# A change to a kernel

A Trainium2 kernel in Tile. Each change is traced through the code before it is run; then its result is given, and at the end why.

## The inputs

From the reference program:

~~~python
D_MODEL = 1024
BATCH = 1
SEQ = 256
DEPTH = 2
D_MIX = 2 * D_MODEL
D_SSD = D_MIX // 2
SSD_HEAD_DIM = 64
SSD_HEADS = D_SSD // SSD_HEAD_DIM
SSD_GROUPS = 2
SSD_HEADS_PER_GROUP = SSD_HEADS // SSD_GROUPS
SSD_STATE = 128
SSD_CHUNK = 128
CONV_WIDTH = 4
D_CONV = D_SSD + 2 * SSD_GROUPS * SSD_STATE
D_SGU = D_MIX - D_SSD
SGU_HEAD_DIM = 128
SGU_HEADS = D_SGU // SGU_HEAD_DIM
SGU_CHUNK = 128
D_IN_PROJ = D_SSD + D_CONV + SSD_HEADS + 2 * D_SGU
D_FF = 3584
N_EXPERTS = 8
TOP_K = 2
N_DENSE = (DEPTH + 1) // 2
N_MOE = DEPTH // 2
EPS = 1e-6
kernel_name = 'hymba_style_ssd_gmlp_moe_trunk'
_drawn_inputs = setup_inputs
def setup_inputs(seed: int = 0) -> dict:
    key = jax.random.key(seed)
    ks = jax.random.split(key, 24)
    f32 = jnp.float32
    def nrm(k, shape, scale):
        return jax.random.normal(k, shape, f32) * scale
    def gain(k, shape):
        return 1.0 + 0.02 * jax.random.normal(k, shape, f32)
    dt0 = jnp.exp(jax.random.uniform(ks[5], (DEPTH, SSD_HEADS), f32, np.log(1e-3), np.log(1e-1)))
    dt_bias = dt0 + jnp.log(-jnp.expm1(-dt0))
    a_log = jnp.log(jax.random.uniform(ks[6], (DEPTH, SSD_HEADS), f32, 1.0, 16.0))
    return {
        'x': jax.random.normal(ks[0], (BATCH, SEQ, D_MODEL), f32),
        'norm_mix_g': gain(ks[1], (DEPTH, D_MODEL)),
        'w_in': nrm(ks[2], (DEPTH, D_MODEL, D_IN_PROJ), D_MODEL ** -0.5),
        'conv_w': nrm(ks[3], (DEPTH, CONV_WIDTH, D_CONV), CONV_WIDTH ** -0.5),
        'conv_b': nrm(ks[4], (DEPTH, D_CONV), 0.02),
        'dt_bias': dt_bias,
        'a_log': a_log,
        'd_skip': gain(ks[7], (DEPTH, SSD_HEADS)),
        'ssd_norm_g': gain(ks[8], (DEPTH, D_SSD)),
        'sgu_norm_g': gain(ks[9], (DEPTH, D_SGU)),
        'sgu_norm_b': nrm(ks[10], (DEPTH, D_SGU), 0.02),
        'w_spatial': nrm(ks[11], (DEPTH, SGU_HEADS, SGU_CHUNK, SGU_CHUNK), SGU_CHUNK ** -0.5),
        'b_spatial': gain(ks[12], (DEPTH, SGU_HEADS, SGU_CHUNK)),
        'sgu_out_g': gain(ks[13], (DEPTH, D_SGU)),
        'w_out': nrm(ks[14], (DEPTH, D_MIX, D_MODEL), D_MIX ** -0.5),
        'norm_ffn_g': gain(ks[15], (DEPTH, D_MODEL)),
        'ffn_w_gate': nrm(ks[16], (N_DENSE, D_MODEL, D_FF), D_MODEL ** -0.5),
        'ffn_w_up': nrm(ks[17], (N_DENSE, D_MODEL, D_FF), D_MODEL ** -0.5),
        'ffn_w_down': nrm(ks[18], (N_DENSE, D_FF, D_MODEL), D_FF ** -0.5),
        'moe_w_router': nrm(ks[19], (N_MOE, D_MODEL, N_EXPERTS), D_MODEL ** -0.5),
        'moe_w_gate': nrm(ks[20], (N_MOE, N_EXPERTS, D_MODEL, D_FF), D_MODEL ** -0.5),
        'moe_w_up': nrm(ks[21], (N_MOE, N_EXPERTS, D_MODEL, D_FF), D_MODEL ** -0.5),
        'moe_w_down': nrm(ks[22], (N_MOE, N_EXPERTS, D_FF, D_MODEL), D_FF ** -0.5),
        'final_norm_g': gain(ks[23], (D_MODEL,)),
    }
def setup_inputs(seed=0):
    import zlib
    import numpy as np
    out = dict(_drawn_inputs(seed))
    spreads = {}
    factors = {'d_skip': 2.914, 'sgu_norm_g': 4.143, 'sgu_norm_b': 2.927, 'final_norm_g': 2.905}
    for name, (base, spread) in spreads.items():
        noise = np.random.default_rng([zlib.crc32(name.encode()), seed]).standard_normal(out[name].shape)
        drawn = base * np.exp(spread * noise) if base else spread * noise
        out[name] = __import__('jax').numpy.asarray(drawn.astype(out[name].dtype))
    for name, factor in factors.items():
        out[name] = (out[name] * factor).astype(out[name].dtype)
    return out
~~~

## The kernel

This version passes the check below.

~~~python
from contextlib import ExitStack, nullcontext
import concourse.bass as bass
import concourse.tile as tile
from concourse import mybir
from concourse._compat import with_exitstack
F32 = mybir.dt.float32
F32R = mybir.dt.float32r
BF16 = mybir.dt.bfloat16
I32 = mybir.dt.int32
AF = mybir.ActivationFunctionType
ALU = mybir.AluOpType
AX = mybir.AxisListType
PSUM = bass.MemoryType.PSUM
P = 128
T = 256
DM = 1024
DFF = 3584
NE = 8
DEPTH = 2
EPS = 1e-6
RW = 96
SILU = 3
MUL = 1
EV = 3
WARM = 48
PRIO = 400
URGENT = 1500
C_XS = 1024
C_BC = 2048
C_DT = 2560
C_U = 2576
C_V = 3600
class Trunk:
    def __init__(self, ctx, tc, a, out, taps=None):
        self.ctx, self.tc, self.nc, self.a, self.out = ctx, tc, tc.nc, a, out
        self.taps = taps or {}
        ctx_pool = lambda **k: ctx.enter_context(tc.tile_pool(**k))
        self.cp = ctx_pool(name="const", bufs=1)
        self.rp = ctx_pool(name="raw", bufs=1)
        self.wp = ctx_pool(name="split", bufs=1)
        self.ps = ctx_pool(name="psum", bufs=4, space=PSUM)
        self.slots, self.order, self.splits = [], [], []
        self.add_slots(self.rp, "raw", 2)
        self.n = 0
    def name(self, s):
        self.n += 1
        return f"{s}{self.n}"
    def tap(self, key, t):
        if key in self.taps:
            self.nc.gpsimd.dma_start(self.taps[key], t)
    def bank(self, tag="ps"):
        return self.ps.tile([P, 512], F32, tag=tag, name=self.name(tag))
    def constants(self, tp):
        nc, cp = self.nc, self.cp
        d = tp.tile([P, P], I32, name="diff")
        nc.gpsimd.iota(d, pattern=[[1, P]], base=0, channel_multiplier=-1)
        self.ident = cp.tile([P, P], F32, name="ident")
        nc.vector.tensor_scalar(self.ident, d, 0.0, None, op0=ALU.is_equal)
        self.le = cp.tile([P, P], F32, name="le")
        nc.vector.tensor_scalar(self.le, d, 0.0, None, op0=ALU.is_ge)
        self.lt = tp.tile([P, P], F32, name="lt")
        nc.vector.tensor_scalar(self.lt, d, 0.0, None, op0=ALU.is_gt)
        self.gt_r = cp.tile([P, P], F32R, name="gt")
        nc.vector.tensor_scalar(self.gt_r, d, 0.0, None, op0=ALU.is_lt)
        self.ones_r = cp.tile([P, P], F32R, name="ones")
        nc.vector.tensor_scalar(self.ones_r, d, -float(2 * P), None, op0=ALU.is_gt)
        self.gt, self.ones = self.gt_r.bitcast(F32), self.ones_r.bitcast(F32)
        s = tp.tile([P, P], I32, name="sloti")
        nc.gpsimd.iota(s, pattern=[[1, P]], base=1, channel_multiplier=0)
        self.slot = cp.tile([P, P], F32, name="slot")
        nc.vector.tensor_copy(self.slot, s)
        self.pair = cp.tile([48, 16], F32, name="pair")
        nc.vector.tensor_add(self.pair, self.ident[0:48, 0:16], self.ident[0:48, 32:48])
        self.lt_b = cp.tile([P, P], BF16, name="lt_b")
        nc.vector.tensor_copy(self.lt_b, self.lt)
        self.ones_b = cp.tile([P, P], BF16, name="ones_b")
        nc.vector.memset(self.ones_b, 1.0)
        self.eps = cp.tile([P, 1], F32, name="eps")
        nc.vector.memset(self.eps, EPS)
        self.warm(AF.Sqrt, self.eps)
        self.keep_warm(WARM)
    def params(self, tp):
        nc, cp, a = self.nc, self.cp, self.a
        rows = tp.tile([P, 2, P], F32, tag="cb", bufs=2, name="prow")
        nc.vector.memset(rows, 0.0)
        self.col = {}
        r = 0
        for key, k in (("ssd_norm_g", 8), ("sgu_out_g", 8), ("conv_b", 12), ("norm_ffn_g", 8)):
            n = 2 * k
            nc.sync.dma_start(rows[r:r + n, 0, :], a[key].rearrange("l (k p) -> (l k) p", p=P))
            self.col[key] = (0, r, k)
            r += n
        nc.sync.dma_start(rows[0:96, 1, :], a["conv_w"].rearrange("l w (k p) -> (l w k) p", p=P))
        sm = tp.tile([P, 3, 32], F32, tag="cb", bufs=2, name="smallbc")
        for i, key in enumerate(("dt_bias", "a_log", "d_skip")):
            nc.sync.dma_start(sm[:, i, :], a[key].rearrange("l h -> (l h)").partition_broadcast(P))
        return rows, sm
    def columns(self, rows, sm):
        nc, cp = self.nc, self.cp
        self.pcol = cp.tile([P, 2, P], F32, name="pcol")
        b = self.bank("acc")
        for i in range(2):
            nc.tensor.transpose(b[:, i * P:(i + 1) * P], rows[:, i, :], self.ident)
        nc.vector.tensor_copy(self.pcol, b[:, :2 * P].rearrange("p (a b) -> p a b", a=2))
        self.dtb = cp.tile([P, 32], F32, name="dtb")
        nc.vector.tensor_copy(self.dtb, sm[:, 0, :])
        self.ea = cp.tile([P, 32], F32, name="ea")
        nc.scalar.activation(self.ea, sm[:, 1, :], AF.Exp)
        self.dcol = cp.tile([P, 16], F32, name="dcol")
        dv = sm[:, 2, :].rearrange("p (x two) -> p x two", two=2)
        nc.vector.tensor_copy(self.dcol[0:64, :], dv[0:64, :, 0])
        nc.vector.tensor_copy(self.dcol[64:128, :], dv[64:128, :, 1])
    def pc(self, key, l, k):
        _, r, n = self.col[key]
        c = r + l * n + k
        return self.pcol[:, 0, c:c + 1]
    def cw(self, l, w, k):
        c = (l * 4 + w) * 12 + k
        return self.pcol[:, 1, c:c + 1]
    def bcast(self, pool, src, tag="bc", bufs=2, queue=None):
        t = pool.tile([P, DM], F32, tag=tag, bufs=bufs, name=self.name(tag))
        (queue or self.nc.gpsimd).dma_start(t, src.partition_broadcast(P))
        return t
    def next_gain(self, src, queue=None):
        self.gain = self.bcast(self.cp, src, "gain", 1, queue)
    def add_slots(self, pool, tag, n):
        self.slots += [(pool, f"{tag}{i}") for i in range(n)]
    def drop_slots(self, pool):
        self.slots = [s for s in self.slots if s[0] is not pool]
    def wload(self, view, k, c, pieces=1):
        slot = self.slots.pop(0)
        self.slots.append(slot)
        pool, tag = slot
        t = pool.tile([P, 4096], F32, tag=tag, name=self.name("raw"))
        t = t.rearrange("p (k c) -> p k c", k=k)
        for i in range(pieces):
            ks = slice(i * k // pieces, (i + 1) * k // pieces)
            self.nc.sync.dma_start(t[:, ks, :], view[:, ks, :])
        return t
    def load_cols(self, w, c0, pieces=1):
        return self.wload(w[:, c0:c0 + 512].rearrange("(k p) c -> p k c", p=P), 8, 512, pieces)
    def load_rows(self, w, r0, pieces=1):
        return self.wload(w[r0:r0 + 512, :].rearrange("(k p) c -> p k c", p=P), 4, 1024, pieces)
    def split(self, src, shape):
        nc = self.nc
        hi = self.wp.tile([P] + shape, F32R, tag="whi", bufs=4, name=self.name("whi"))
        lo = self.wp.tile([P] + shape, F32R, tag="wlo", bufs=4, name=self.name("wlo"))
        first, second = self.order.pop(0)() if self.order else (None, None)
        with self.tc.high_priority(offset=self.ahead):
            with self.behind(first):
                a = nc.scalar.copy(hi, src)
            with self.behind(second):
                b = nc.vector.tensor_sub(lo, src, hi.bitcast(F32))
        self.splits = self.splits[-3:] + [(a, b)]
        return hi, lo
    def behind(self, ins):
        return nullcontext() if ins is None else self.tc.issue_after(ins.ins)
    def subs_cols(self, raw):
        for j in range(4):
            hi, lo = self.split(raw[:, 2 * j:2 * j + 2, :], [2, 512])
            for kk in range(2):
                yield 2 * j + kk, hi[:, kk, :], lo[:, kk, :]
    def subs_rows(self, raw):
        for k in range(4):
            hi, lo = self.split(raw[:, k, :], [1024])
            yield k, hi, lo
    def mm3(self, out, sh, sl, mh, ml, start, stop, skip=False):
        mm = self.nc.tensor.matmul
        mm(out, sh, mh, start=start, stop=False, skip_group_check=skip)
        mm(out, sh, ml, start=False, stop=False, skip_group_check=skip)
        self.last_mm = mm(out, sl, mh, start=False, stop=stop, skip_group_check=skip)
        return self.last_mm
    def proj_T(self, raw, x, tag="ps"):
        xh, xl = x
        b = [self.bank(tag) for _ in range(2)]
        for k, hi, lo in self.subs_cols(raw):
            for f in range(4):
                self.mm3(b[f // 2][:, (f % 2) * T:(f % 2 + 1) * T],
                         hi[:, f * P:(f + 1) * P], lo[:, f * P:(f + 1) * P],
                         xh[:, k, :], xl[:, k, :],
                         start=(k == 0 and f % 2 == 0), stop=(k == 7), skip=True)
        return b
    def proj_tok(self, raw, x, ntok=2, tag="ps", by_token=False, between=None):
        xh, xl = x
        b = [self.bank(tag) for _ in range(ntok)]
        subs = self.subs_cols(raw)
        for group, toks in self.walk(subs, ntok, by_token):
            for t in toks:
                ts = slice(t * P, (t + 1) * P)
                if t == 1 and between is not None:
                    between()
                for k, hi, lo in group:
                    self.mm3(b[t], xh[:, k, ts], xl[:, k, ts], hi, lo, start=(k == 0), stop=(k == 7))
        return b
    @staticmethod
    def walk(subs, ntok, by_token):
        if by_token:
            yield list(subs), range(ntok)
        else:
            for s in subs:
                yield [s], range(ntok)
    def down(self, raw, x, k0, acc, first, last, ntok=2):
        xh, xl = x
        ns = [slice(n * 512, (n + 1) * 512) for n in range(2)]
        outer = [(t, range(2)) for t in range(ntok)] if last and ntok > 1 else None
        subs = self.subs_rows(raw)
        after = None
        for group in ([list(subs)] if outer else ([x] for x in subs)):
            for t, halves in outer or [(t, range(2)) for t in range(ntok)]:
                ts = slice(t * P, (t + 1) * P)
                with self.behind(after if outer else None):
                    for k, hi, lo in group:
                        for n in halves:
                            after = self.mm3(acc[t][n], xh[:, k0 + k, ts], xl[:, k0 + k, ts], hi[:, ns[n]], lo[:, ns[n]],
                                             start=(first and k == 0), stop=(last and k == 3))
    def split_psum(self, hi, lo, b):
        return self.nc.scalar.copy(hi, b), self.nc.vector.tensor_sub(lo, b, hi.bitcast(F32))
    def warm(self, func, after):
        j = self.cp.tile([P, 1], F32, tag="junk", name=self.name("junk"))
        self.nc.scalar.activation(j, after, func, scale=0.0, bias=self.ones[:, 0:1])
    def keep_warm(self, n):
        b = self.bank()
        for _ in range(n):
            self.nc.tensor.matmul(b[:, :P], self.ones_b, self.lt_b, start=True, stop=True)
    def rstd(self, pool, ss, n, name):
        r = pool.tile([P, 1], F32, tag="rstd", bufs=8, name=self.name(name))
        self.sqrt = self.nc.scalar.activation(r, ss, AF.Sqrt, bias=self.eps, scale=1.0 / n)
        self.nc.vector.reciprocal(r, r)
        return r
    def rstd_vec(self, pool, ss, n, name):
        nc = self.nc
        w = ss.shape[-1]
        t = [pool.tile([P, w], F32, tag=f"nw{i}", bufs=2, name=self.name(name)) for i in range(3)]
        x, y, z = t
        nc.vector.tensor_scalar(x, ss, 1.0 / n, EPS, op0=ALU.mult, op1=ALU.add)
        yi = y.bitcast(I32)
        nc.vector.tensor_scalar(yi, x.bitcast(I32), 1, None, op0=ALU.logical_shift_right)
        nc.vector.tensor_scalar(yi, yi, -1.0, float(0x5f3759df), op0=ALU.mult, op1=ALU.add)
        for _ in range(3):
            nc.vector.tensor_mul(z, y, y)
            nc.vector.scalar_tensor_tensor(z, z, -0.5, x, op0=ALU.mult, op1=ALU.mult)
            nc.vector.scalar_tensor_tensor(y, z, 1.5, y, op0=ALU.add, op1=ALU.mult)
        return y
    def rms_scale(self, pool, c, scratch):
        ss = pool.tile([P, 1], F32, tag="ss", bufs=4, name=self.name("ss"))
        self.nc.scalar.activation(scratch, self.h[:, c, :], AF.Square, accum_out=ss)
        return self.rstd(pool, ss, DM, "rn")
    def norm_T(self, pool, g, xh, xl, hn):
        sqrt, scale, (hi, lo) = self._norm_T(pool, g, xh, xl, hn, 0)
        added = []
        def add():
            added.append(self.rest(self.splits[-1][1]))
            return sqrt, lo
        self.order = [lambda: (sqrt, scale), add] + [lambda: (hi, added[0])] * 2
        return lambda: self._norm_T(pool, g, xh, xl, hn, 1, hi)
    def _norm_T(self, pool, g, xh, xl, hn, c, after=None):
        nc = self.nc
        with self.tc.high_priority(offset=URGENT):
            with self.behind(after):
                r = self.rms_scale(pool, c, hn[:, c, :])
            sqrt = self.sqrt
            scale = nc.vector.scalar_tensor_tensor(hn[:, c, :], self.h[:, c, :], r, g, op0=ALU.mult, op1=ALU.mult)
            for q in range(2):
                b = self.bank()
                for k in range(4):
                    kk = 4 * q + k
                    nc.tensor.transpose(b[:, k * P:(k + 1) * P], hn[:, c, kk * P:(kk + 1) * P], self.ident)
                bv = b.rearrange("p (k t) -> p k t", k=4)
                d = slice(4 * q, 4 * q + 4), slice(c * P, (c + 1) * P)
                last = self.split_psum(xh[:, d[0], d[1]], xl[:, d[0], d[1]], bv)
        return sqrt, scale, last
    def conv(self, mp, l, b, f0, dst):
        nc = self.nc
        acc = mp.tile([P, 2, T], F32, tag="cacc", bufs=2, name=self.name("cacc"))
        for i in range(2):
            k = f0 + i
            src = b[:, i * T:(i + 1) * T]
            nc.scalar.activation(acc[:, i, :], src, AF.Identity, scale=self.cw(l, 3, k), bias=self.pc("conv_b", l, k))
            for s in range(1, 4):
                nc.vector.scalar_tensor_tensor(acc[:, i, s:], src[:, :T - s], self.cw(l, 3 - s, k),
                                               acc[:, i, s:], op0=ALU.mult, op1=ALU.add)
        nc.scalar.activation(dst, acc, AF.Silu)
    def router(self, l, i):
        nc = self.nc
        self.wr = self.cp.tile([P, 7 * NE + RW], F32, name="wr")
        nc.vector.memset(self.wr[:, 8 * NE:], 0.0)
        wr = self.wr[:, 0:8 * NE].rearrange("p (k e) -> p k e", k=8)
        nc.gpsimd.dma_start(wr, self.a["moe_w_router"][i].rearrange("(k p) e -> p k e", p=P))
        _, r0, n = self.col["norm_ffn_g"]
        g = self.pcol[:, 0, r0 + l * n:r0 + l * n + n, None]
        nc.vector.tensor_tensor(wr, wr, g.to_broadcast([P, 8, NE]), op=ALU.mult)
    def softplus_dt(self, mp, l, b):
        nc = self.nc
        tl = lambda s: mp.tile([P, 2, 16], F32, tag=s, name=self.name(s))
        hb = lambda t: t[:, None, l * 16:(l + 1) * 16].to_broadcast([P, 2, 16])
        x, ab, u, den, s, s2, q, dt, da = (tl("dt" + str(i)) for i in range(9))
        nc.vector.tensor_add(x, b, hb(self.dtb))
        nc.vector.scalar_tensor_tensor(ab, x, -1.0, x, op0=ALU.mult, op1=ALU.max)
        nc.scalar.activation(u, ab, AF.Exp, scale=-1.0)
        nc.vector.tensor_scalar(den, u, 2.0, None, op0=ALU.add)
        nc.vector.reciprocal(den, den)
        nc.vector.tensor_mul(s, u, den)
        nc.vector.tensor_mul(s2, s, s)
        nc.vector.tensor_scalar(q, s2, 1.0 / 15.0, None, op0=ALU.mult)
        for k in (13, 11, 9, 7, 5, 3):
            nc.vector.scalar_tensor_tensor(q, q, 1.0 / k, s2, op0=ALU.add, op1=ALU.mult)
        nc.vector.scalar_tensor_tensor(q, q, 1.0, s, op0=ALU.add, op1=ALU.mult)
        nc.vector.tensor_scalar(dt, x, 0.0, None, op0=ALU.max)
        nc.vector.scalar_tensor_tensor(dt, q, 2.0, dt, op0=ALU.mult, op1=ALU.add)
        nc.vector.scalar_tensor_tensor(da, dt, -1.0, hb(self.ea), op0=ALU.mult, op1=ALU.mult)
        return dt, da
    def sum_sq(self, mp, y, c, ss_bank, col):
        nc = self.nc
        ys = y[:, :, c * P:(c + 1) * P]
        sq = mp.tile([P, 8, P], F32, tag="sq", bufs=1, name=self.name("sq"))
        nc.scalar.activation(sq, ys, AF.Square)
        red = mp.tile([P, P], F32, tag="red", bufs=2, name=self.name("red"))
        nc.vector.tensor_reduce(red, sq.rearrange("p k t -> p t k"), axis=AX.X, op=ALU.add)
        nc.tensor.matmul(ss_bank[:, col:col + 1], red, self.ones[:, 0:1], start=True, stop=True)
    def split_y(self, y, yh, yl, key, l):
        nc = self.nc
        for k in range(8):
            g = self.pc(key, l, k)
            nc.scalar.activation(yh[:, k, :], y[:, k, :], AF.Identity, scale=g)
            nc.vector.scalar_tensor_tensor(yl[:, k, :], y[:, k, :], g, yh[:, k, :].bitcast(F32),
                                           op0=ALU.mult, op1=ALU.subtract)
    def mixer(self, l, mp, sp):
        nc, a = self.nc, self.a
        w_in, w_out = a["w_in"][l], a["w_out"][l]
        big = lambda s, tag=None, bufs=1, dt=F32: mp.tile([P, 8, T], dt, tag=tag or s, bufs=bufs, name=self.name(s))
        xh, xl = (self.mx.tile([P, 8, T], F32R, tag=s, name=self.name(s)) for s in ("xh", "xl"))
        hn = mp.tile([P, 2, DM], F32, tag="u", name=self.name("hn"))
        raws = [self.load_cols(w_in, C_V, 4)]
        rows = self.params(sp) if l == 0 else None
        raws.append(self.load_cols(w_in, C_V + 512))
        dma = (nc.sync if l == 0 else nc.gpsimd).dma_start
        wd = sp.tile([P, 8, 16], F32, tag="wd", name=self.name("wd"))
        ws = sp.tile([P, 8, P], F32, tag="xde", name=self.name("ws"))
        bsp = sp.tile([P, 8, P], F32, tag="bsp", name=self.name("bsp"))
        vg, vb = (sp.tile([P, DM], F32, tag="bc", bufs=2, name=self.name("bc")) for _ in range(2))
        dma(ws, a["w_spatial"][l].rearrange("h i j -> i h j"))
        dma(wd, w_in[:, C_DT:C_DT + 16].rearrange("(k p) c -> p k c", p=P))
        dma(vg, a["sgu_norm_g"][l].partition_broadcast(P))
        dma(vb, a["sgu_norm_b"][l].partition_broadcast(P))
        dma(bsp, a["b_spatial"][l].partition_broadcast(P))
        if l:
            second = self.norm_T(sp, self.gain, xh, xl, hn)
        else:
            second = None
            for c in range(2):
                _, _, (hi, lo) = self._norm_T(sp, self.gain, xh, xl, hn, c)
                if c == 0:
                    self.order = [lambda after=(hi, lo): after]
        x = (xh, xl)
        v = sp.tile([P, 2, DM], F32, tag="hv", name=self.name("v"))
        def v_half(j):
            self.ahead = PRIO if l or j else 0
            b = self.proj_tok(raws[j], x, by_token=(l > 0 and j == 0), between=None if j else second)
            for t in range(2):
                nc.scalar.activation(v[:, t, 512 * j:512 * j + 512], b[t], AF.Gelu)
        v_half(0)
        self.next_gain(a["norm_ffn_g"][l])
        if rows is not None:
            self.columns(*rows)
        nc.gpsimd.affine_select(ws, ws, pattern=[[0, 8], [-1, P]], compare_op=ALU.is_ge, fill=0.0,
                                base=0, channel_multiplier=1)
        wsT = sp.tile([P, 8, P], F32, tag="wsT", name=self.name("wsT"))
        for q in range(2):
            b = self.bank("acc")
            with self.behind(self.last_mm):
                for i in range(4):
                    nc.tensor.transpose(b[:, i * P:(i + 1) * P], ws[:, 4 * q + i, :], self.ident)
            nc.vector.tensor_copy(wsT[:, 4 * q:4 * q + 4, :], b.rearrange("p (h i) -> p h i", h=4))
        v_half(1)
        mv = sp.tile([P, 2, 2], F32, tag="mv", name=self.name("mv"))
        for t in range(2):
            st = sp.tile([P, 2, 6], F32, tag="bst", bufs=2, name=self.name("bst"))
            for j in range(2):
                nc.vector.bn_stats(st[:, j, :], v[:, t, 512 * j:512 * j + 512])
            nc.vector.bn_aggr(mv[:, t, :], st)
        shift = sp.tile([P, 2], F32, tag="dt0", name=self.name("shift"))
        nc.vector.tensor_scalar(shift, mv[:, :, 0], -1.0, None, op0=ALU.mult)
        for t in range(2):
            nc.scalar.activation(v[:, t, :], v[:, t, :], AF.Identity, bias=shift[:, t:t + 1])
        r = self.rstd_vec(sp, mv[:, :, 1], 1.0, "rv")
        for t in range(2):
            nc.vector.scalar_tensor_tensor(v[:, t, :], v[:, t, :], r[:, t:t + 1], vg, op0=ALU.mult, op1=ALU.mult)
            nc.vector.tensor_add(v[:, t, :], v[:, t, :], vb)
        u = big("u")
        for c in range(2):
            cs = slice(c * P, (c + 1) * P)
            for q in range(2):
                b = self.bank("acc")
                for i in range(4):
                    hd = 4 * q + i
                    nc.tensor.matmul(b[:, i * P:(i + 1) * P], v[:, c, hd * P:(hd + 1) * P], wsT[:, hd, :], start=True, stop=True)
                nc.vector.tensor_add(u[:, 4 * q:4 * q + 4, cs], b.rearrange("p (h i) -> p h i", h=4), bsp[:, 4 * q:4 * q + 4, :])
        bcT = sp.tile([P, 4, T], F32, tag="bcT", name=self.name("bcT"))
        b = self.proj_T(self.load_cols(w_in, C_BC), x)
        for i in range(2):
            self.conv(sp, l, b[i], 8 + 2 * i, bcT[:, 2 * i:2 * i + 2, :])
        if l % 2:
            self.router(l, l // 2)
        xs = big("xs")
        xdt = sp.tile([P, 2, DM], F32, tag="xdt", name=self.name("xdt"))
        for j in range(2):
            b = self.proj_T(self.load_cols(w_in, C_XS + 512 * j), x)
            for i in range(2):
                f0 = 4 * j + 2 * i
                self.conv(sp, l, b[i], f0, xs[:, f0:f0 + 2, :])
        wdt = mp.tile([P, 8, P], F32R, tag="yh", name=self.name("wdt"))
        nc.gpsimd.memset(wdt.bitcast(F32), 0.0)
        self.split_psum(wdt[:, :, 0:16], wdt[:, :, 32:48], wd)
        b = self.bank("acc")
        for k in range(8):
            for n in range(2):
                nc.tensor.matmul(b[:, :T], wdt[:, k, :], x[n][:, k, :], start=(k + n == 0), stop=(k + n == 8))
        dtT = sp.tile([48, T], F32, tag="btok", name=self.name("dtT"))
        nc.vector.tensor_copy(dtT, b[0:48, :T])
        b = self.bank("acc")
        for t in range(2):
            nc.tensor.matmul(b[:, 16 * t:16 * t + 16], dtT[:, t * P:(t + 1) * P], self.pair, start=True, stop=True)
        dt, da = self.softplus_dt(sp, l, b[:, :32].rearrange("p (c h) -> p c h", c=2))
        sc = lambda s: sp.tile([P, 16, P], F32, tag="sc", bufs=2, name=self.name(s))
        dec = []
        dah = sp.tile([P, 2, 16], F32R, tag="dt1", name=self.name("dah"))
        dal = sp.tile([P, 2, 16], F32, tag="dt3", name=self.name("dal"))
        nc.scalar.copy(dah, da)
        nc.vector.tensor_sub(dal, da, dah.bitcast(F32))
        def seg(b, w, e, q):
            for n in range(2):
                m = e[q // 2][:, n, 4 * (q % 2):4 * (q % 2) + 4, :].rearrange("p h t -> p (h t)")
                nc.tensor.matmul(b, w, m, start=(n == 0), stop=(n == 1))
        btok = sp.tile([P, 2 * P], F32, tag="btok", name=self.name("btok"))
        cexp = None
        for c in range(2):
            cs = slice(c * P, (c + 1) * P)
            e = []
            for g in range(2):
                both = mp.tile([P, 2, 8, P], F32R, tag=("yh", "yl")[g], name=self.name("e"))
                nc.vector.tensor_tensor(both[:, 0], self.le[:, None, :].to_broadcast([P, 8, P]),
                                        dah.bitcast(F32)[:, c, 8 * g:8 * g + 8, None].to_broadcast([P, 8, P]), op=ALU.mult)
                for i in range(8):
                    nc.scalar.activation(both[:, 1, i, :], self.le, AF.Copy, scale=dal[:, c, 8 * g + i:8 * g + i + 1])
                e.append(both)
            d = sc("d")
            for q in range(4):
                b = self.bank("acc")
                seg(b, self.gt_r, e, q)
                nc.scalar.activation(d[:, 4 * q:4 * q + 4, :], b.rearrange("p (h t) -> p h t", h=4), AF.Exp)
            cb = sp.tile([P, 2, P], F32, tag="cb", bufs=2, name=self.name("cb"))
            b = self.bank("acc")
            for gr in range(2):
                nc.tensor.matmul(b[:, gr * P:(gr + 1) * P], bcT[:, gr, cs], bcT[:, 2 + gr, cs], start=True, stop=True)
            for gr in range(2):
                nc.vector.tensor_mul(cb[:, gr, :], b[:, gr * P:(gr + 1) * P], self.le)
                nc.vector.tensor_mul(d[:, 8 * gr:8 * gr + 8, :], d[:, 8 * gr:8 * gr + 8, :],
                                     cb[:, gr:gr + 1, :].to_broadcast([P, 8, P]))
            dec.append(d)
            if c == 1:
                cexp = sc("cexp")
                for q in range(4):
                    b = self.bank("acc")
                    seg(b, self.ones_r, e, q)
                    nc.scalar.activation(cexp[:, 4 * q:4 * q + 4, :], b.rearrange("p (h t) -> p h t", h=4), AF.Exp)
                for gr in range(2):
                    nc.vector.tensor_mul(cexp[:, 8 * gr:8 * gr + 8, :], cexp[:, 8 * gr:8 * gr + 8, :],
                                         bcT[:, 2 + gr:3 + gr, cs].to_broadcast([P, 8, P]))
            for q in range(2):
                b = self.bank("acc")
                for i in range(4):
                    nc.tensor.transpose(b[:, i * P:(i + 1) * P], xs[:, 4 * q + i, cs], self.ident)
                nc.vector.tensor_tensor(xdt[:, c, 512 * q:512 * q + 512].rearrange("p (h e) -> p h e", h=8),
                                        b.rearrange("p (h e) -> p h e", h=8),
                                        dt[:, c, 8 * q:8 * q + 8, None].to_broadcast([P, 8, 64]), op=ALU.mult)
            if c == 0:
                b = self.bank("acc")
                nc.tensor.matmul(b[:, :16], self.gt, da[:, 0, :], start=True, stop=True)
                dte = sp.tile([P, 16], F32, tag="dte", name=self.name("dte"))
                nc.scalar.activation(dte, b[:, :16], AF.Exp)
                b = self.bank("acc")
                for gr in range(2):
                    nc.tensor.transpose(b[:, gr * P:(gr + 1) * P], bcT[:, gr, cs], self.ident)
                nc.scalar.copy(btok, b[:, :2 * P])
                xde = sp.tile([P, DM], F32, tag="xde", name=self.name("xde"))
                nc.vector.tensor_tensor(xde.rearrange("p (h e) -> p h e", h=16),
                                        xdt[:, 0, :].rearrange("p (h e) -> p h e", h=16),
                                        dte[:, :, None].to_broadcast([P, 16, 64]), op=ALU.mult)
                prev = sp.tile([P, DM], F32, tag="prev", name=self.name("prev"))
                for gr in range(2):
                    b = self.bank("acc")
                    nc.tensor.matmul(b, btok[:, gr * P:(gr + 1) * P], xde[:, 512 * gr:512 * gr + 512], start=True, stop=True)
                    nc.scalar.copy(prev[:, 512 * gr:512 * gr + 512], b)
            for q in range(2):
                b = self.bank("acc")
                for i in range(4):
                    for j in range(2):
                        hd = 2 * (4 * q + i) + j
                        o = b[64 * j:64 * j + 64, i * P:(i + 1) * P]
                        hs = slice(hd * 64, hd * 64 + 64)
                        nc.tensor.matmul(o, xdt[:, c, hs], d[:, hd, :], start=True, stop=(c == 0))
                        if c == 1:
                            nc.tensor.matmul(o, prev[:, hs], cexp[:, hd, :], start=False, stop=True)
                for i in range(4):
                    f = 4 * q + i
                    nc.vector.scalar_tensor_tensor(xs[:, f, cs], xs[:, f, cs], self.dcol[:, l * 8 + f:l * 8 + f + 1],
                                                   b[:, i * P:(i + 1) * P], op0=ALU.mult, op1=ALU.add)
        return x, xs, u
    def mixer_out(self, l, mp, xpool, x, xs, u):
        nc, a = self.nc, self.a
        w_in, w_out = a["w_in"][l], a["w_out"][l]
        big = lambda s, tag=None, bufs=1, dt=F32: mp.tile([P, 8, T], dt, tag=tag or s, bufs=bufs, name=self.name(s))
        for j in range(2):
            b = self.proj_T(self.load_cols(w_in, C_U + 512 * j), x)
            for i in range(2):
                f0 = 4 * j + 2 * i
                ug = self.mb.tile([P, 2, T], F32, tag="zu", bufs=2, name=self.name("ug"))
                nc.scalar.activation(ug, b[i].rearrange("p (f t) -> p f t", f=2), AF.Gelu)
                nc.vector.tensor_mul(u[:, f0:f0 + 2, :], u[:, f0:f0 + 2, :], ug)
        gh, gl = big("gh", "yh", dt=F32R), big("gl", "yl", dt=F32R)
        self.split_y(u, gh, gl, "sgu_out_g", l)
        for j in range(2):
            b = self.proj_T(self.load_cols(w_in, 512 * j), x)
            for i in range(2):
                f0 = 4 * j + 2 * i
                z = self.mb.tile([P, 2, T], F32, tag="zu", bufs=2, name=self.name("z"))
                nc.scalar.activation(z, b[i].rearrange("p (f t) -> p f t", f=2), AF.Silu)
                nc.vector.tensor_mul(xs[:, f0:f0 + 2, :], xs[:, f0:f0 + 2, :], z)
        self.add_slots(xpool, "rawx", 4)
        self.slots = self.slots[2:] + self.slots[:2]
        acc = [[self.bank("acc") for _ in range(2)] for _ in range(2)]
        for j in range(2):
            self.down(self.load_rows(w_out, DM + 512 * j), (gh, gl), 4 * j, acc, j == 0, j == 1)
        ssb = self.bank()
        for c in range(2):
            self.sum_sq(self.mb, u, c, ssb, c)
        r = self.rstd_vec(self.mb, ssb[:, 0:2], DM, "rg")
        yh, yl = (self.mx.tile([P, 8, T], F32R, tag=s, name=self.name(s)) for s in ("xh", "xl"))
        self.split_y(xs, yh, yl, "ssd_norm_g", l)
        self.add_h(acc, r)(None)
        ssb = self.bank("acc")
        for c in range(2):
            self.sum_sq(self.mb, xs, c, ssb, c)
        r = self.rstd_vec(self.cp, ssb[:, 0:2], DM, "rs")
        acc = [[self.bank() for _ in range(2)] for _ in range(2)]
        self.warm(AF.Sqrt, r[:, 0:1])
        for j in range(2):
            self.down(self.load_rows(w_out, 512 * j), (yh, yl), 4 * j, acc, j == 0, j == 1)
        self.rest = self.add_h(acc, r)
    def add_h(self, acc, r=None):
        self._add_h(acc, r, 0)
        return lambda after: self._add_h(acc, r, 1, after)
    def _add_h(self, acc, r, t, after=None):
        nc = self.nc
        with self.tc.high_priority(offset=URGENT), self.behind(after):
            for n in range(2):
                hs = self.h[:, t, n * 512:(n + 1) * 512]
                if r is None:
                    ins = nc.vector.tensor_add(hs, acc[t][n], hs)
                else:
                    ins = nc.vector.scalar_tensor_tensor(hs, acc[t][n], r[:, t:t + 1], hs, op0=ALU.mult, op1=ALU.add)
        return ins
    def ffn(self, l, i, fp):
        nc, a = self.nc, self.a
        wg, wu, wd = a["ffn_w_gate"][i], a["ffn_w_up"][i], a["ffn_w_down"][i]
        xh = fp.tile([P, 8, T], F32R, name=self.name("fxh"))
        xl = fp.tile([P, 8, T], F32R, name=self.name("fxl"))
        hn = fp.tile([P, 2, DM], F32, name=self.name("fhn"))
        second = self.norm_T(fp, self.gain, xh, xl, hn)
        x = (xh, xl)
        acc = [[self.bank("acc") for _ in range(2)] for _ in range(2)]
        nch = DFF // 512
        pend = None
        def turn(hh, hl, sg):
            for q in range(2):
                b = self.bank()
                for k in range(4):
                    nc.tensor.transpose(b[:, k * P:(k + 1) * P], sg[:, q, k * P:(k + 1) * P], self.ident)
                ts = slice(q * P, (q + 1) * P)
                self.split_psum(hh[:, :, ts], hl[:, :, ts], b.rearrange("p (k t) -> p k t", k=4))
        for c in range(nch + 1):
            cur = None
            if c < nch:
                hh = fp.tile([P, 4, T], F32R, tag="hh", bufs=2, name=self.name("hh"))
                hl = fp.tile([P, 4, T], F32R, tag="hl", bufs=2, name=self.name("hl"))
                sg = fp.tile([P, 2, 512], F32, tag="sg", bufs=2, name=self.name("sg"))
                proj = (lambda raw, between=None: self.proj_tok(raw, x, by_token=True, between=between)) if c == 0 else (
                    lambda raw, between: self.proj_T(raw, x))
                bg = proj(self.load_cols(wg, 512 * c), second)
                if c == 1:
                    turn(*pend, sg0)
                if c == 0:
                    self.next_gain(a["norm_mix_g"][l + 1])
                for q in range(2):
                    nc.scalar.activation(sg[:, q, :], bg[q], AF.Silu)
                bu = proj(self.load_cols(wu, 512 * c), None)
                for q in range(2):
                    nc.vector.tensor_mul(sg[:, q, :], bu[q], sg[:, q, :])
                    if c == 0:
                        sg0 = sg
                    else:
                        s = slice(2 * q, 2 * q + 2)
                        self.split_psum(hh[:, s, :], hl[:, s, :], sg[:, q, :].rearrange("p (f t) -> p f t", f=2))
                if c == nch - 1:
                    self.warm(AF.Sqrt, hh[:, 3, T - 1:T].bitcast(F32))
                cur = (hh, hl)
            if pend is not None:
                self.down(self.load_rows(wd, 512 * (c - 1)), pend, 0, acc, c == 1, c == nch)
            pend = cur
        self.rest = self.add_h(acc)
    def moe(self, l, i, ep):
        nc, a = self.nc, self.a
        hn = ep.tile([P, 2, DM], F32, name="mhn")
        xt = [ep.tile([P, 8, P], F32, tag=s, name="mxt") for s in ("exh", "exl")]
        tl = lambda s, dt=F32: ep.tile([P, 2, NE], dt, name=s)
        gates, mask, pos = tl("gates"), tl("mask", BF16), tl("pos")
        with self.tc.high_priority(offset=URGENT):
            finish = self.route(ep, hn, xt, self.wr, gates, mask)
            b = self.bank()
            nc.tensor.matmul(b[:, 0:NE], self.lt_b, mask[:, 0, :], start=True, stop=True)
            nc.tensor.matmul(b[:, NE:2 * NE], self.ones_b, mask[:, 0, :], start=True, stop=False)
            nc.tensor.matmul(b[:, NE:2 * NE], self.lt_b, mask[:, 1, :], start=False, stop=True)
            nc.vector.scalar_tensor_tensor(pos, b[:, :2 * NE].rearrange("p (c e) -> p c e", c=2), 1.0, mask,
                                           op0=ALU.add, op1=ALU.mult)
            first = self.gather(ep, hn, pos[:, :, 0:1])
            finish()
        self.order = [lambda: (None, None)] * 2 + [lambda: (self.sqrt, self.chosen)] * 2
        self.tap("gates", gates)
        self.tap("pos", pos)
        b = self.bank()
        for t in range(2):
            nc.tensor.matmul(b[:, 0:NE], self.ones_b, mask[:, t, :], start=(t == 0), stop=(t == 1))
        cmax = ep.tile([P, 1], F32, name="cmax")
        nc.vector.tensor_reduce(cmax, b[:, 0:NE], axis=AX.X, op=ALU.max)
        cint = ep.tile([P, 1], I32, name="cint")
        nc.vector.tensor_copy(cint, cmax)
        pos2 = tl("pos2")
        nc.vector.tensor_scalar(pos2, pos, -float(P), None, op0=ALU.add)
        most = nc.values_load(cint[0:1, 0:1], min_val=0, max_val=T)
        w = a["moe_w_gate"][i], a["moe_w_up"][i], a["moe_w_down"][i]
        self.experts(ep, hn, pos, gates, *w, range(NE), first)
        self.finish(ep)
        with self.tc.If(most > P):
            self.experts(ep, hn, pos2, gates, *w, range(NE))
            self.finish(ep)
    def finish(self, ep):
        nc = self.nc
        o = [ep.tile([P, DM], F32, tag=s, name=self.name("o")) for s in ("exl", "ey")]
        ss = ep.tile([P, 2, 2], F32, tag="ssf", name=self.name("ssf"))
        halves = [slice(512 * n, 512 * n + 512) for n in range(2)]
        for n in range(2):
            for c in range(2):
                nc.scalar.activation(o[c][:, halves[n]], self.h[:, c, halves[n]], AF.Square, accum_out=ss[:, c, n:n + 1])
        for c in range(2):
            nc.vector.tensor_add(ss[:, c, 0:1], ss[:, c, 0:1], ss[:, c, 1:2])
            r = self.rstd(ep, ss[:, c, 0:1], DM, "rn")
            for n in range(2):
                nc.vector.scalar_tensor_tensor(o[c][:, halves[n]], self.h[:, c, halves[n]], r, self.gain[:, halves[n]],
                                               op0=ALU.mult, op1=ALU.mult)
                nc.sync.dma_start(self.out[0, c * P:(c + 1) * P, halves[n]], o[c][:, halves[n]])
    def route(self, ep, hn, xt, wr, gates, mask):
        nc = self.nc
        lg = ep.tile([P, 2, NE], F32, name="lg")
        lower = ep.tile([P, NE, NE], F32, tag="esg", name="lower")
        e = self.slot[:, :NE]
        nc.vector.tensor_tensor(lower, e[:, None, :].to_broadcast([P, NE, NE]),
                                e[:, :, None].to_broadcast([P, NE, NE]), op=ALU.is_lt)
        for c in range(2):
            for q in range(2):
                b = self.bank()
                for k in range(4):
                    kk = 4 * q + k
                    nc.tensor.transpose(b[:, k * P:(k + 1) * P], self.h[:, c, kk * P:(kk + 1) * P], self.ident)
                (nc.vector.tensor_copy if q else nc.scalar.copy)(xt[c][:, 4 * q:4 * q + 4, :], b.rearrange("p (k t) -> p k t", k=4))
            if c == 0:
                self.rest(None)
        rs = []
        for c in range(2):
            with self.behind(self.sqrt if c else None):
                rs.append(self.rms_scale(ep, c, hn[:, c, :]))
        self.warm(AF.Exp, rs[1])
        sqrt = self.sqrt
        for c in range(2):
            b = self.bank()
            for k in range(8):
                mm = nc.tensor.matmul(b[:, 0:RW], xt[c][:, k, :], wr[:, NE * k:NE * k + RW], start=(k == 0), stop=(k == 7))
            nc.vector.tensor_scalar(lg[:, c, :], b[:, 0:NE], rs[c], None, op0=ALU.mult)
            scale = nc.vector.scalar_tensor_tensor(hn[:, c, :], self.h[:, c, :], rs[c], self.gain, op0=ALU.mult, op1=ALU.mult)
        with self.behind(mm):
            self.keep_warm(36)
        tl = lambda s: ep.tile([P, 2, NE], F32, name=self.name(s))
        col = lambda s: ep.tile([P, 2], F32, name=self.name(s))
        wide = lambda t: t[:, :, None].to_broadcast([P, 2, NE])
        pairs = [P, 2, NE, NE]
        tt = nc.vector.tensor_tensor
        both = ep.tile([P, 2, P], F32, tag="sel", name="pairs")
        gt, eq = (both[:, n, :].rearrange("p (t i j) -> p t i j", t=2, i=NE) for n in range(2))
        theirs, own = lg[:, :, None, :].to_broadcast(pairs), lg[:, :, :, None].to_broadcast(pairs)
        place = tl("place")
        tt(eq, theirs, own, op=ALU.is_equal)
        tt(gt, theirs, own, op=ALU.is_gt)
        tt(eq, eq, lower[:, None, :, :].to_broadcast(pairs), op=ALU.mult)
        tt(gt, gt, eq, op=ALU.add)
        nc.vector.tensor_reduce(place, gt, axis=AX.X, op=ALU.add)
        nc.vector.tensor_scalar(mask, place, 1.5, None, op0=ALU.is_lt)
        def finish():
            pick, top = [tl("pick") for _ in range(2)], [col("top") for _ in range(2)]
            for n in range(2):
                nc.vector.tensor_scalar(pick[n], place, float(n), None, op0=ALU.is_equal)
                at = tl("at")
                tt(at, pick[n], lg, op=ALU.mult)
                nc.vector.tensor_reduce(top[n], at, axis=AX.X, op=ALU.add)
            e2, w1, w2 = col("e2"), col("w1"), col("w2")
            nc.vector.tensor_sub(e2, top[1], top[0])
            nc.scalar.activation(e2, e2, AF.Exp)
            nc.vector.tensor_scalar(w1, e2, 1.0, None, op0=ALU.add)
            nc.vector.reciprocal(w1, w1)
            nc.vector.tensor_mul(w2, e2, w1)
            for n, w in ((0, w1), (1, w2)):
                tt(pick[n], pick[n], wide(w), op=ALU.mult)
            nc.vector.tensor_add(gates, pick[0], pick[1])
        return finish
    def gather(self, ep, hn, pos):
        nc = self.nc
        sel = ep.tile([P, 2, P], F32, tag="sel", name=self.name("sel"))
        self.chosen = nc.vector.tensor_tensor(sel, self.slot[:, None, :].to_broadcast([P, 2, P]),
                                              pos.to_broadcast([P, 2, P]), op=ALU.is_equal)
        xh = ep.tile([P, 8, P], F32R, tag="exh", name=self.name("exh"))
        xl = ep.tile([P, 8, P], F32R, tag="exl", name=self.name("exl"))
        for q in range(2):
            b = self.bank()
            for k in range(4):
                kk = 4 * q + k
                for t in range(2):
                    nc.tensor.matmul(b[:, k * P:(k + 1) * P], hn[:, t, kk * P:(kk + 1) * P], sel[:, t, :],
                                     start=(t == 0), stop=(t == 1))
            s = slice(4 * q, 4 * q + 4)
            self.split_psum(xh[:, s, :], xl[:, s, :], b.rearrange("p (k t) -> p k t", k=4))
        selT = ep.tile([P, 2, P], F32R, tag="selT", bufs=2, name=self.name("selT"))
        b = self.bank()
        for t in range(2):
            nc.tensor.transpose(b[:, t * P:(t + 1) * P], sel[:, t, :], self.ident)
        nc.scalar.copy(selT, b[:, :2 * P].rearrange("p (c t) -> p c t", c=2))
        return (xh, xl), selT
    def scatter(self, ep, acc, selT, gate, final):
        nc = self.nc
        halves = [slice(512 * n, 512 * n + 512) for n in range(2)]
        y = [None, None]
        def take(n):
            y[n] = ep.tile([P, 2, 512], F32R, tag="exh" if final and n else "ey", name=self.name("ey"))
            self.split_psum(y[n][:, 0, :], y[n][:, 1, :], acc[0][n])
        def give(n):
            for t in range(2):
                b = self.bank()
                nc.tensor.matmul(b, selT[:, t, :], y[n][:, 0, :], start=True, stop=False)
                nc.tensor.matmul(b, selT[:, t, :], y[n][:, 1, :], start=False, stop=True)
                hs = self.h[:, t, halves[n]]
                nc.vector.scalar_tensor_tensor(hs, b, gate[:, t, :], hs, op0=ALU.mult, op1=ALU.add)
        take(0)
        if final:
            take(1)
        yield
        give(0)
        if not final:
            take(1)
            yield
        give(1)
    def experts(self, ep, hn, pos, gates, wg, wu, wd, which, first=None):
        nc = self.nc
        nch = DFF // 512
        e0, end = which[0], which[-1] + 1
        ready = {e0: first or self.gather(ep, hn, pos[:, :, e0:e0 + 1])}
        pend, tail = None, None
        def turned(sg, late=True):
            b = self.bank()
            with self.behind(self.last_mm if late else None):
                for k in range(4):
                    nc.tensor.transpose(b[:, k * P:(k + 1) * P], sg[:, k * P:(k + 1) * P], self.ident)
            return b
        def halved(b, after=(None, None)):
            hh = ep.tile([P, 4, P], F32R, tag="ehh", name=self.name("ehh"))
            hl = ep.tile([P, 4, P], F32R, tag="ehl", name=self.name("ehl"))
            with self.tc.high_priority(offset=URGENT), self.behind(after[0]), self.behind(after[1]):
                self.split_psum(hh, hl, b.rearrange("p (k t) -> p k t", k=4))
            return hh, hl
        for e, c in [(e, c) for e in which for c in range(nch)] + [(end, 0)]:
            cur = None
            if e < end:
                x, selT = ready[e]
                near_end = e == end - 1 and c == nch - 1
                pieces = 4 if e == end - 1 and c >= nch - 3 else 1
                bg = self.proj_tok(self.load_cols(wg[e], 512 * c, pieces), x, 1)[0]
                if pend is not None:
                    pend = pend[:2] + (turned(pend[2]), pend[3])
                sg = ep.tile([P, 512], F32, tag="esg", name=self.name("esg"))
                bu = self.proj_tok(self.load_cols(wu[e], 512 * c, pieces), x, 1)[0]
                if pend is not None:
                    pend = pend[:2] + (halved(pend[2], self.splits[EV]), pend[3])
                with self.tc.high_priority(offset=URGENT), self.behind(self.splits[SILU][0]):
                    nc.scalar.activation(sg, bg, AF.Silu)
                if c == nch - 1 and e + 1 < end:
                    ready[e + 1] = self.gather(ep, hn, pos[:, :, e + 1:e + 2])
                if near_end:
                    with self.tc.high_priority(offset=URGENT):
                        nc.vector.tensor_mul(sg, bu, sg)
                    early = halved(turned(sg, False))
                    self.warm(AF.Sqrt, early[0][:, 3, P - 1:P].bitcast(F32))
            if tail is not None:
                next(tail, None)
            if pend is not None:
                pe, pch, hT, pselT = pend
                if pch == 0:
                    acc = [[self.bank("acc") for _ in range(2)]]
                self.down(self.load_rows(wd[pe], 512 * pch, pieces), hT, 0, acc, pch == 0, pch == nch - 1, 1)
                if e == end and first is not None:
                    self.next_gain(self.a["final_norm_g"], nc.sync)
                if pch == nch - 1:
                    tail = self.scatter(ep, acc, pselT, gates[:, :, pe:pe + 1], e == end)
                    next(tail)
            if e < end:
                if not near_end:
                    with self.tc.high_priority(offset=URGENT), self.behind(None if pend is None else self.splits[MUL][1]):
                        nc.vector.tensor_mul(sg, bu, sg)
                cur = (e, c, early if near_end else sg, selT)
            pend = cur
        next(tail, None)
    def run(self):
        nc, tc, a = self.nc, self.tc, self.a
        self.rest = lambda after: None
        self.h = self.cp.tile([P, 2, DM], F32, name="h")
        nc.sync.dma_start(self.h[:, 0, :], a["x"][0, 0:P, :])
        self.gain = self.cp.tile([P, DM], F32, tag="gain", name="gain")
        nc.sync.dma_start(self.gain, a["norm_mix_g"][0].partition_broadcast(P))
        nc.sync.dma_start(self.h[:, 1, :], a["x"][0, P:2 * P, :])
        with tc.tile_pool(name="setup", bufs=1, side="right") as tp:
            self.constants(tp)
        for l in range(DEPTH):
            last = l == DEPTH - 1
            pool = lambda s: tc.tile_pool(name=f"{s}{l}", bufs=1, reuse_waits="tile")
            with pool("mixa") as mp, pool("mixb") as self.mb, pool("mixx") as self.mx:
                with tc.tile_pool(name=f"ssd{l}", bufs=1, side="right", reuse_waits="tile") as sp:
                    st = self.mixer(l, mp, sp)
                xp = tc.tile_pool(name=f"raw{l}", bufs=1, side="right", reuse_waits="tile")
                xpool = xp.__enter__()
                self.mixer_out(l, mp, xpool, *st)
            self.tap(f"mix{l}", self.h)
            if l % 2 == 0:
                with pool("ffn") as fp:
                    self.ffn(l, l // 2, fp)
                self.tap(f"ffn{l}", self.h)
            else:
                with pool("rawe") as rp, pool("moe") as ep:
                    self.add_slots(rp, "rawe", 2)
                    self.moe(l, l // 2, ep)
                    self.drop_slots(rp)
            self.drop_slots(xpool)
            xp.__exit__(None, None, None)
@with_exitstack
def trunk_kernel(ctx: ExitStack, tc: tile.TileContext, ins, out, taps=None):
    Trunk(ctx, tc, ins, out, taps).run()
_INS = ['x', 'norm_mix_g', 'w_in', 'conv_w', 'conv_b', 'dt_bias', 'a_log', 'd_skip', 'ssd_norm_g',
        'sgu_norm_g', 'sgu_norm_b', 'w_spatial', 'b_spatial', 'sgu_out_g', 'w_out', 'norm_ffn_g',
        'ffn_w_gate', 'ffn_w_up', 'ffn_w_down', 'moe_w_router', 'moe_w_gate', 'moe_w_up',
        'moe_w_down', 'final_norm_g']
def kernel(**inputs):
    import numpy as np
    import concourse.bacc as bacc
    from concourse.bass_utils import run_bass_kernel_spmd
    nc = bacc.Bacc("TRN2", target_bir_lowering=False, num_devices=1)
    arrays, ins = {}, {}
    for name in _INS:
        arr = np.ascontiguousarray(inputs[name])
        arrays[f"in_{name}_dram"] = arr
        ins[name] = nc.dram_tensor(f"in_{name}_dram", arr.shape, mybir.dt.from_np(arr.dtype), kind="ExternalInput").ap()
    out = nc.dram_tensor("out_0_dram", (1, T, DM), F32, kind="ExternalOutput").ap()
    with tile.TileContext(nc) as tc:
        trunk_kernel(tc, ins, out)
    r = run_bass_kernel_spmd(nc, [arrays], core_ids=[0])
    return r.results[0]["out_0_dram"]
~~~

## The check

Each version is built for the chip and then run in the instruction-level simulator with its race detector on. The run must end, and the outputs must be finite and agree with the reference within bounds. A version can fail by a data race, a semaphore race, a deadlock, NaN or inf, wrong values, a read of memory that it has not written, or a refusal by the build. The simulator fills memory that was never written with NaN and refuses most reads of bytes that still belong to an earlier tile. Tile gives a tile its slot at its first write; tiles of one tag take their slots in the order in which the code first writes them, while other ready work may be reordered; a deadlock over slots is found when the kernel is built.

## Change 1, to the kernel above

~~~diff
--- before.py
+++ after.py
@@ -22,6 +22,7 @@
 SILU = 3
 MUL = 1
 EV = 3
+WAIT = 2
 WARM = 48
 PRIO = 400
 URGENT = 1500
@@ -781,7 +782,7 @@
             hh = ep.tile([P, 4, P], F32R, tag="ehh", name=self.name("ehh"))
             hl = ep.tile([P, 4, P], F32R, tag="ehl", name=self.name("ehl"))
             with self.tc.high_priority(offset=URGENT), self.behind(after[0]), self.behind(after[1]):
-                self.split_psum(hh, hl, b.rearrange("p (k t) -> p k t", k=4))
+                self.halved = self.split_psum(hh, hl, b.rearrange("p (k t) -> p k t", k=4))
             return hh, hl
         for e, c in [(e, c) for e in which for c in range(nch)] + [(end, 0)]:
             cur = None
@@ -804,7 +805,7 @@
                     with self.tc.high_priority(offset=URGENT):
                         nc.vector.tensor_mul(sg, bu, sg)
                     early = halved(turned(sg, False))
-                    self.warm(AF.Sqrt, early[0][:, 3, P - 1:P].bitcast(F32))
+                    self.order = [lambda: (None, None)] * WAIT + [lambda: self.halved]
             if tail is not None:
                 next(tail, None)
             if pend is not None:
@@ -812,6 +813,9 @@
                 if pch == 0:
                     acc = [[self.bank("acc") for _ in range(2)]]
                 self.down(self.load_rows(wd[pe], 512 * pch, pieces), hT, 0, acc, pch == 0, pch == nch - 1, 1)
+                if e == end:
+                    with self.behind(self.splits[-1][0]):
+                        self.warm(AF.Sqrt, self.eps)
                 if e == end and first is not None:
                     self.next_gain(self.a["final_norm_g"], nc.sync)
                 if pch == nch - 1:
~~~

### Trace

1. The hunks in order.
   - Constant `WAIT = 2` is added.
   - `halved` stores the pair from `split_psum` in `self.halved`: a ScalarE copy and a VectorE subtract.
   - At `near_end`, the `warm(AF.Sqrt, early...)` goes, and `self.order` becomes two `(None, None)` lambdas plus `lambda: self.halved`.
   - After `down`, when `e == end`, `warm(AF.Sqrt, self.eps)` is issued behind `self.splits[-1][0]`. It touches tag "junk" of `cp`, `eps` and `ones`.

2. Is `self.halved` clobbering something? `halved` is a local function in `experts`, while `self.halved` is an attribute. The class has no method of that name (methods: `split`, `split_psum`, `behind`, `warm`). The calls `halved(pend[2], ...)` and `halved(turned(sg, False))` resolve to the local closure. `split_psum` returns a tuple `(copy, sub)`, so the unpacking `first, second = self.order.pop(0)()` gets two instructions with `.ins`, as `self.splits` pairs already do.

3. Which splits consume the order list? At `near_end` (e=7, c=6), `turned` and `halved` call no `split`. Then `tail` is None or advanced: `next(tail, None)` runs `give`, with no `split`. `pend` is (7, 5), so `down(load_rows(wd[7], 2560, pieces))` runs `subs_rows`: four splits. Splits 0 and 1 take `(None, None)`; split 2 takes `self.halved`; split 3 finds an empty list. Was the old list empty? In `moe` the four entries are used by the first `proj_tok`'s four splits, long before.

4. Can these edges form a cycle? Split 2 of `down` for pch=5 has its ScalarE copy behind the early `hh` copy, and its subtract behind the early `hl` subtract. The early halves depend on `turned(sg, False)`, which needs `sg = bu*sg`, the projections bg and bu for c=6, and slots of tags "ehh" and "ehl".

5. Those tags live in `ep`, with bufs=1. At c=6, `halved(pend[2], ...)` writes ehh/ehl for chunk 5, and its readers are the matmuls of `down` for pch=5. Then `early = halved(turned(sg, False))` requests a second ehh tile, before that `down` is written. Does one slot hold both? `ep` comes from `pool("moe")`, which has `bufs=1`, and neither tile call gives a `bufs`. So the early hh takes the slot only after the chunk-5 hh is released, that is after the last matmul of `down` pch=5, which reads `hT` at k=0..3 with the split's hi and lo.

6. So the early copy waits for the k=3 and k=2 matmuls of `down` pch=5. The k=2 matmuls read the `whi`/`wlo` written by split 2. Split 2's copy now carries an edge from the early copy: `with self.behind(first): a = nc.scalar.copy(hi, src)`. The chain is: early copy waits for release of chunk-5 hh; release waits for matmul k=2; matmul k=2 waits for split 2's copy; split 2's copy waits for the early copy. That is a closed cycle.

7. Does the base code place this early tile safely? There the `warm` only reads early hh and nothing in `down` pch=5 waits on it on a required edge, so the early copy could be scheduled after those matmuls. Is the tile's release order able to escape? In the tile framework a release depends on all accessors of the tile, the matmuls of `down` among them, although they are traced later. `issue_after` adds an edge between instructions of the same engine, ScalarE to ScalarE here, VectorE to VectorE for the subtract. The lo side repeats the cycle through tag "ehl". Another slot would open it, and none exists.

8. Does `WAIT = 2` avoid it? Splits 0 and 1 are free, but k=2 and k=3 also read `hT`, since `group` covers k=0..3 in every `down`. Any edge onto a split in this `down` closes the cycle.

9. The remaining hunk: at (end, 0), `splits[-1]` is the last split of the last `down`, a ScalarE copy; `warm` on ScalarE follows it. `eps` and `ones` were written in `constants`; "junk" has one slot with an earlier writer whose value is unread. It closes. In the `If` pass the `self.halved` entry is again set by that pass's own early call, with the same shape, and the same cycle recurs there.

10. Weighing: no unwritten read, no new space and no race were found. The cycle of steps 5 and 6 is present on every schedule, because it uses slot release and explicit edges. The forecast is that the scheduler runs out of ready work around the early `hh` of expert 7 and the build reports a deadlock.

Verdict before the run: it deadlocks (chance of passing: 5 in 100).

### Result

The version deadlocked.

~~~text
DeadlockException: Deadlock detected!
Tile ehh2763_14346 (needed by I-14348, InstTensorCopy from kernel.py::218) is waiting for a slot of tag 'ehh' of pool 'moe1' (bufs=1); all of that tag's slots are held by ehh2760_14335.
If the tiles on a line above must be live at the same time, raise bufs= for their tag or give some of them another tag.
  line 880, in kernel: with tile.TileContext(nc) as tc:
~~~

## Trying a fix

Steps 5 and 6 found it: `ehh2763_14346` is the early tile, `ehh2760_14335` the chunk-5 tile in the only slot, I-14348 the waiting copy. The edge must miss that slot's readers; `WAIT = 6` moves it from chunk 5's `down` to the third split of chunk 6's.

~~~diff
--- before.py
+++ after.py
@@ -23,5 +23,5 @@
 MUL = 1
 EV = 3
-WAIT = 2
+WAIT = 6
 WARM = 48
 PRIO = 400
~~~

Chunk 5's four splits and the next two of chunk 6 take empty entries; the seventh takes `self.halved`. Chunk 5's matmuls then finish without the early copy and free both slots. Chunk 6's matmuls read the early halves anyway, so the edge runs forward. The list is empty before the `If` pass. No space is added. The remaining risk is the moved `warm`, which reads only constants; a second fault looks unlikely. Chance of passing: 90 in 100.

The patched version passed the check.

The run confirms that moving the edge ends the deadlock; the patched version was not run on a chip. It cures the fault, but gives up holding chunk 5's third split behind the early pair. "The edge must miss that slot's readers" is too strong: early halves under "exh" and "exl", last read by chunk 6's projections, look like another cure, which was not run. The moved `warm` was not tested alone.

## Why change 1 failed

The rule comes from the code and the message: an instruction needed to free a slot must not be ordered behind the write that needs that slot. Before the change the order list was empty by then, so no split of chunk 5's `down` waited for the early copy, and the early copy could simply wait for those matmuls.

On a chip. The build stops while the instructions are being ordered, so no program exists and nothing reaches a chip.

The trace in hindsight. The forecast was right and by the right cause: steps 5 and 6 decided it.

Step 3 is false in "`next(tail, None)` runs `give`": expert 6's `tail` is made at (7, 0) and ends at (7, 2), so at (7, 6) the call runs nothing.

Step 8 is false in "`group` covers k=0..3 in every `down`": with `ntok=1`, `outer` is None and each group holds one k. Its point survives, because each of the four steps reads `hT`.

The message does not name the "ehl" side of the cycle in step 7, and the recurrence inside `If` in step 9 was not run alone. The patch moves the subtract's edge and the `If` pass's edges too, so its passing run does not test either one alone.

To carry over. When an edge is queued onto later splits through a consumed list, count which split pops it, and check that nothing which must finish before the edge's source can get its slot waits for that split.
